# A change to a kernel

A Trainium2 kernel in raw Bass. Each change is traced through the code before it is run; then its result is given, and at the end why.

## The inputs

From the reference program:

~~~python
D_MODEL = 1024
BATCH = 1
SEQ = 256
DEPTH = 2
CTX_LEN = 256
GRID_W = 64
HEAD_DIM = 64
SSM_WIDTH = 512
SSM_GROUP = 16
SSM_GROUPS = SSM_WIDTH // SSM_GROUP
SSM_STATE = 64
DT_MIN = 0.001
DT_MAX = 0.1
GQA_HEADS = 8
GQA_KV_HEADS = 2
GQA_WIDTH = GQA_HEADS * HEAD_DIM
GQA_KV_WIDTH = GQA_KV_HEADS * HEAD_DIM
NA_HEADS = 8
NA_WIDTH = NA_HEADS * HEAD_DIM
NA_WIN_H = 8
NA_WIN_W = 16
Q_BLOCK = 128
ROPE_BASE = 10000.0
N_BRANCH = 3
IN_WIDTHS = (SSM_WIDTH, GQA_WIDTH, GQA_KV_WIDTH, GQA_KV_WIDTH, NA_WIDTH, NA_WIDTH, NA_WIDTH, N_BRANCH * D_MODEL)
IN_WIDTH = sum(IN_WIDTHS)
N_EXPERTS = 16
N_EXPERT_GROUPS = 4
EXPERTS_PER_GROUP = N_EXPERTS // N_EXPERT_GROUPS
TOP_K = 2
EXPERT_FF = 512
NORM_EPS = 1e-6
kernel_name = "hybrid_s5_gqa_natten_moe_dit"
~~~

The reference program's inputs, by name, type and shape:

~~~text
x: float32 [1, 256, 1024]
c: float32 [1, 1024]
ctx: float32 [1, 256, 1024]
c_ctx: float32 [1024]
w_mod: float32 [2, 1024, 6144]
b_mod: float32 [2, 6144]
norm1_g: float32 [2, 1024]
norm2_g: float32 [2, 1024]
w_in: float32 [2, 1024, 5888]
ssm_lam_re: float32 [2, 2, 32, 64]
ssm_lam_im: float32 [2, 2, 32, 64]
ssm_log_dt: float32 [2, 2, 32]
ssm_b_re: float32 [2, 2, 32, 64, 16]
ssm_b_im: float32 [2, 2, 32, 64, 16]
ssm_c_re: float32 [2, 2, 32, 16, 64]
ssm_c_im: float32 [2, 2, 32, 16, 64]
ssm_d: float32 [2, 512]
ssm_w_glu: float32 [2, 512, 512]
gqa_q_norm_g: float32 [2, 64]
gqa_k_norm_g: float32 [2, 64]
na_rpb: float32 [2, 8, 15, 31]
w_branch: float32 [2, 3, 512, 1024]
w_out: float32 [2, 1024, 1024]
router_w: float32 [1024, 16]
router_b: float32 [16]
moe_w_gate: float32 [2, 16, 1024, 512]
moe_w_up: float32 [2, 16, 1024, 512]
moe_w_down: float32 [2, 16, 512, 1024]
final_norm_g: float32 [1024]
~~~

## The kernel

This version passes the check below. Parts that the changes do not touch are left out, as marked.

~~~python
import math
from contextlib import ExitStack
import numpy as np
import concourse.bass as bass
from concourse import mybir
F32 = mybir.dt.float32
ALU = mybir.AluOpType
ACT = mybir.ActivationFunctionType
AX = mybir.AxisListType
P = 128
D = 1024
KD = D // P
CTX, LAT = 256, 256
NTOK = CTX + LAT
LAYERS = 2
GRID_W = 64
# ... lines 17 to 19 left out
WID = 512
KW = WID // P
WIN_W = 16
RPB_ROWS, RPB_COLS = 15, 31
RPB_PAD = 2 * GRID_W - 1
NGRP, GRP, NST = 32, 16, 64
STEP = P // GRP
NCH = NTOK // STEP
NCC = CTX // STEP
GQ = 4
NQ = NGRP // GQ
NPOS = 2 * STEP + 1
NEXP, EGRP = 16, 4
KF = 4
EPS = 1e-6
FAR = 1e30
ROUND = 12582912.0
SLOT = 2048
RING = 6
# ... lines 39 to 46 left out
S = []
for _parts in PARTS:
# ... lines 49 to 51 left out
        _at += _n
    _s["moe"] = _at
# ... lines 54 to 61 stand in the diff
        out[name] = slice(at, at + n)
        at += n
    return out, at
MISC, N_MISC = columns(("bmod", 48), ("n1", KD), ("n2", KD), ("qg", 1), ("kg", 1))
SSM, N_SSM = columns(("lre", NGRP), ("lim", NGRP), ("ldt", NGRP), ("bre", NGRP * GRP), ("bim", NGRP * GRP),
                     ("cre", NGRP * GRP), ("cim", NGRP * GRP))
# ... lines 68 to 79 stand in the diff
            for br in range(2) for i in range(KW) for half in range(2)
            for q0 in range(0 if layer == 0 else CTX, NTOK, P)]
LAG = 3
# ... lines 83 to 122 left out
class Link:
    def __init__(self, eng, sem):
        self.eng, self.sem, self.n = eng, sem, 0
    def __call__(self, ins, more=0):
        self.n += 1
        ins.then_inc(self.sem, 1)
        self.eng.wait_ge(self.sem, self.n + more)
def spread(ap, axis, n):
    v = ap.unsqueeze(axis)
    shape = list(v.shape)
    shape[axis] = n
    return v.broadcast_to(shape)
def backbone(nc, xT, wpack, misc, ssm, dskip, rpb, const, late, outT):
    ctx = ExitStack()
    with ctx:
        def sb(name, shape):
            return ctx.enter_context(nc.sbuf_tensor(name, shape, F32))
        def sem(name):
            return ctx.enter_context(nc.semaphore(name))
        def sems(name, n):
# ... lines 143 to 148 stand in the diff
        con = sb("con", [P, N_CON])
        mis = sb("mis", [P, LAYERS, N_MISC])
        qa = sb("qa", [P, KW, NTOK])
        ka = sb("ka", [P, NTOK])
        va = sb("va", [P, NTOK // P, P])
        qn = sb("qn", [P, KW, NTOK])
        kn = sb("kn", [P, KW, NTOK])
        vn = sb("vn", [P, NTOK // P, WID])
# ... lines 157 to 159 left out
        mrow = sb("mrow", [P, 512])
        rstd = sb("rstd", [P, NTOK])
        qsq = sb("qsq", [P, NTOK])
        qrs = rstd
# ... lines 164 to 170 stand in the diff
            n = int(np.prod(shape))
            assert start + n <= ARENA, (start, shape)
            v = arena[0:parts, start:start + n]
            if len(shape) > 1:
                names = "abcd"[:len(shape)]
                v = v.rearrange(f"p ({' '.join(names)}) -> p {' '.join(names)}", **dict(zip(names, shape)))
            return v, start + n
# ... lines 178 to 194 left out
        zs, _ = cut(SSM["bre"].start, [GQ, (NPOS - 2) * GRP], parts=GRP)
# ... lines 196 to 202 left out
        probs, a5 = cut(a4, [LAG + 1, NTOK])
        pt, a5 = cut(a5, [2, NTOK // P, P])
        yt, a5 = cut(a5, [KW, STEP * NCH])
        z, a5 = cut(a5, [KW, NTOK])
        mg, _ = cut(a3, [KD, NTOK])
# ... lines 208 to 229 stand in the diff
        tile_full, tile_free = sems("tile_full", BANKS), sems("tile_free", BANKS)
        turn_full, turn_free = sems("turn_full", 2), sems("turn_free", 2)
        out_full, out_free = sems("out_full", 2), sems("out_free", 2)
        dve_link, act_link, pool_link = sem("dve_link"), sem("act_link"), sem("pool_link")
        csil_zero, csil_done, mod_done = sem("csil_zero"), sem("csil_done"), sem("mod_done")
        sq_done, root_done, hx_done, h_done = sem("sq_done"), sem("root_done"), sem("hx_done"), sem("h_done")
        ssm_in = sem("ssm_in")
        u_out, ug_in, y_out, y_in = sem("u_out"), sem("ug_in"), sem("y_out"), sem("y_in")
        wm_done, scan_done = sem("wm_done"), sem("scan_done")
        trig_in, trig_out = sem("trig_in"), sem("trig_out")
        pow_done, cp_done, zd_done, tm_in = sem("pow_done"), sem("cp_done"), sem("zd_done"), sem("tm_in")
        qsq_done, qroot_done, qnorm_done, rope_done = (
            sem("qsq_done"), sem("qroot_done"), sem("qnorm_done"), sem("rope_done"))
        bias_in, bias_done = sem("bias_in"), sem("bias_done")
        max_done, inv_done, prob_done = sem("max_done"), sem("inv_done"), sem("prob_done")
# ... lines 245 to 260 stand in the diff
        def s_(name):
            return sm[:, SSM[name]]
        def bank(job):
            return tile_ps[:, JOB[job] % BANKS, :]
        def wait_full(eng, job, beyond=0):
            n = JOB[job]
            eng.wait_ge(tile_full[n % BANKS], n // BANKS + 1 + beyond)
        def wait_taken(eng, job, beyond=0):
            n = JOB[job]
            eng.wait_ge(tile_free[n % BANKS], n // BANKS + 1 + beyond)
        def wait_bank(pe, job, beyond=0):
# ... lines 272 to 276 left out
        def free(job, ins):
            ins.then_inc(tile_free[JOB[job] % BANKS], 1)
# ... lines 279 to 303 stand in the diff
            sp.dma_start(con[:], const_dram).then_inc(const_in, 16)
            sp.dma_start(mis[:], misc.rearrange("l p n -> p l n")).then_inc(const_in, 16)
            sp.dma_start(x[:], xT.rearrange("(k p) n -> p k n", p=P)).then_inc(const_in, 16)
            def load(dst, arrived, n):
                src = wpack[n] if isinstance(n, int) else wpack[bass.ds(n, 1)].rearrange("a p n -> (a p) n")
                sp.dma_start(dst, src).then_inc(arrived, 16)
# ... lines 310 to 316 stand in the diff
                    for n in range(RING):
                        sp.wait_ge(slot_used, (i - 1) * RING + (base + n + 1))
                        load(ring[:, n, :], slot_in[n], i * RING + (first + n))
                for n in range(n_static // RING * RING, n_static):
                    sp.wait_ge(slot_used, base + n - RING + 1)
                    load(ring[:, n % RING, :], slot_in[n % RING], first + n)
                for n in range(RING):
                    held = (n_static - 1 - n) // RING * RING + n
                    sp.wait_ge(slot_used, base + held + 1)
                    load(ring[:, n, :], slot_in[n], first + n_static + n)
                for o in range(2):
                    sp.wait_ge(out_free[o], (l + 1) * KW)
                sp.wait_ge(glu_done, (l + 1) * KW)
# ... lines 330 to 341 stand in the diff
            sp.wait_ge(stored, 16 * KD)
        @block.tensor
        def _(pe):
            def mm(out, lhsT, rhs, start=True, stop=True):
                return nc.tensor.matmul(out, lhsT, rhs, start=start, stop=stop)
            def slot(l, n, parts=KD):
                pe.wait_ge(slot_in[n % RING], 16 * (loads_before(l, n % RING) + n // RING + 1))
# ... lines 349 to 370 left out
            def modulation(l, n, first_slot, at, release=1):
                job = (l, "mr", n)
                wait_bank(pe, job)
                for half in range(2):
                    w = slot(at, first_slot + half, 4)
                    for k in range(4):
                        ins = mm(bank(job)[32 * k:32 * k + 32, :], csil[:, 4 * half + k, :], w[:, k, :],
                                 half == 0, half == 1)
                        if k == 0 and (release or half):
                            ins.then_inc(slot_used, 1 if half else release)
# ... lines 381 to 388 left out
            def projection(job, c0):
                l, kind, m = (*job, 0)[:3]
                at = S[l]
# ... lines 392 to 407 left out
            for l in range(LAYERS):
                c0 = 0 if l == 0 else CTX
                at = S[l]
# ... lines 411 to 489 left out
                for n in range(len(us) + LAG + 1):
                    if n < len(us):
                        br, i, half, q0, nk = us[n]
# ... lines 493 to 526 left out
                for hf in range(2):
                    for b in range(3):
                        n = at["mix"] + (hf * 3 + b) * 3
                        for m in range(KW):
                            w = slot(l, n + (0 if m < 2 else 2))
                            first = hf + b == 0
# ... lines 533 to 548 left out
                tiles = range(c0 // P, NTOK // P)
# ... lines 550 to 560 left out
                pe.wait_ge(chosen, l + 1)
# ... lines 562 to 564 left out
                for t in tiles:
                    product(job, [(c("model_mean"), pick[:, s]) for s in tiles if s < t] +
                            [(lat_[:, LATE["before"]], pick[:, t])],
                            bank(job)[:, t * NEXP:(t + 1) * NEXP], 0, t == tiles[0], False)
                product(job, [(c("model_mean"), pick[:, t]) for t in tiles], bank(job)[:, 64:64 + NEXP], 0, False)
# ... lines 570 to 633 stand in the diff
            A = nc.scalar.activation
            link = Link(act, act_link)
            def copy(job, out, src):
                wait_full(act, job)
                free(job, nc.scalar.copy(out, src))
            def squares(nn, c0, ready):
                for k in range(KD):
                    ready(k)
                    A(h[:, k, c0:], x[:, k, c0:], ACT.Square).then_inc(sq_done, 1)
            def root(nn, job, c0):
                wait_taken(act, job)
                A(rstd[:, c0:], rstd[:, c0:], ACT.Sqrt).then_inc(root_done, 1)
# ... lines 646 to 653 left out
            def copy_rows(l, n):
                at = mod_order.index((l, n))
                if at:
                    wait_full(act, (*mod_order[at - 1][:1], "mc", mod_order[at - 1][1]))
                copy((l, "mr", n), mrow[:], bank((l, "mr", n)))
            def copy_projection(job, c0):
                l, kind, m = (*job, 0)[:3]
# ... lines 661 to 673 left out
            def trigonometry(l):
                act.wait_ge(ssm_in, 32 * (l + 1))
                A(t8[:, 0], s_("ldt"), ACT.Exp).then_inc(trig_out, 1)
                act.wait_ge(trig_in, 2 * l + 1)
                A(t8[:, 1], t8[:, 1], ACT.Exp).then_inc(trig_out, 1)
                act.wait_ge(trig_in, 2 * l + 2)
                A(t8[:, 4], t8[:, 2], ACT.Sin).then_inc(trig_out, 1)
                A(t8[:, 5], t8[:, 2], ACT.Sin, scale=0.5).then_inc(trig_out, 1)
# ... lines 682 to 689 left out
            def head_squares(l, m, c0):
                t = c0 if m < KW else 0
                src = qa[:, m, t:] if m < KW else ka[:, t:]
                if m == 0:
                    for i in range(KW):
                        wait_taken(act, (l, "qa", i))
# ... lines 696 to 698 left out
                A(qsq[:, t:], src, ACT.Square).then_inc(qsq_done, 1)
            act.wait_ge(const_in, 48)
            act.wait_ge(csil_zero, 1)
            A(csil[:, :, 0:2], c("c").rearrange("p (k s) -> p k s", s=2), ACT.Silu).then_inc(csil_done, 1)
# ... lines 703 to 709 stand in the diff
                if l == 0:
# ... lines 711 to 737 left out
                for q in range(NQ + 1):
# ... lines 739 to 753 left out
                    if q <= KW:
                        t = c0 if q < KW else 0
                        wait_taken(act, (l, "qk_ms", q))
                        A(qrs[:, t:], qrs[:, t:], ACT.Sqrt).then_inc(qroot_done, 1)
# ... lines 758 to 767 left out
                for n in range(len(us) + LAG + 2):
# ... lines 769 to 785 left out
                    if B >= 0 and us[B][2:4] == (1, NTOK - P):
# ... lines 787 to 789 left out
                        nc.scalar.copy(bo[1 + br][:, i, c0:], out_ps[:, O % 2, c0:]).then_inc(out_free[O % 2], 1)
# ... lines 791 to 796 left out
                act.dma_start(lat_, late).then_inc(late_in, 16)
# ... lines 798 to 815 left out
                A(rt[:, 3, c0 // P:], rt[:, 2, c0 // P:], ACT.Exp).then_inc(re_done, 1)
# ... lines 817 to 845 stand in the diff
            job = (l, "st", q)
            gs = slice(q * GQ, (q + 1) * GQ)
# ... lines 848 to 853 left out
        def _(dve):
            link = Link(dve, dve_link)
            TT, TS, STT, CP = dve.tensor_tensor, dve.tensor_scalar, dve.scalar_tensor_tensor, dve.tensor_copy
            def discretise(l):
# ... lines 858 to 867 left out
                TS(th, th, PI_BELOW, -PI_BELOW, ALU.min, ALU.max).then_inc(trig_in, 1)
# ... lines 869 to 922 left out
                CP(a8s[:, 1, 1], a8i).then_inc(pow_done, 1)
# ... lines 924 to 932 left out
            def route(l, c0):
                t0 = c0 // P
                T = NTOK // P - t0
                R = lambda k, n=NEXP: rt[:, k, t0:, 0:n]
# ... lines 937 to 939 left out
                def first_max(out, src, n, m, tmp):
                    link(dve.tensor_reduce(col(m), src, AX.X, ALU.max))
                    link(TT(R(tmp, n), src, wide(col(m), n), ALU.is_equal))
                    iota = spread(c("iota")[:, 0:n], 1, T)
                    link(STT(R(tmp, n), R(tmp, n), -64.0, iota, ALU.mult, ALU.add))
                    link(dve.tensor_reduce(col(m), R(tmp, n), AX.X, ALU.min))
                    link(TT(out, R(tmp, n), wide(col(m), n), ALU.is_equal))
# ... lines 947 to 951 left out
                TT(R(2), R(0), wide(col(1), NEXP), ALU.subtract).then_inc(rl_done, 1)
# ... lines 953 to 958 left out
                one = lambda e: s4[:, :, :, e]
# ... lines 960 to 969 left out
                first_max(Q(16), Q(15), EGRP, 17, 18)
                in_g = spread(Q(16), 3, EGRP)
                r19 = R(19).rearrange("p t (g e) -> p t g e", e=EGRP)
                r20 = R(20).rearrange("p t (g e) -> p t g e", e=EGRP)
# ... lines 974 to 1012 stand in the diff
                v = mods[:, l].rearrange("p a k s -> p (a k) s")[:, 4 * n:4 * n + 4]
                wait_full(dve, job)
                free(job, TT(v, bank(job)[:, 0:8].rearrange("p (t s) -> p t s", s=2),
                             spread(mis[:, l, MISC["bmod"]][:, 4 * n:4 * n + 4], 2, 2), ALU.add))
# ... lines 1017 to 1024 left out
            for l in range(LAYERS):
                c0 = 0 if l == 0 else CTX
                segs = range(c0 // CTX, 2)
                ms = lambda k: mis[:, l, MISC[k]]
                mod = mods[:, l]
# ... lines 1030 to 1043 left out
                for q in range(NQ):
# ... lines 1045 to 1054 left out
                    TT(wm[:, 1], wm[:, 1], wtmp, ALU.add).then_inc(wm_done, 1)
# ... lines 1056 to 1059 left out
                for i in range(NCH):
                    now, nxt = st[:, :, :, i], st[:, :, :, i + 1]
# ... lines 1062 to 1094 left out
                for n in range(len(us) + LAG + 1):
                    if n < len(us):
                        br, i, half, q0, nk = us[n]
# ... lines 1098 to 1123 left out
                for n, (hf, b, m) in enumerate((hf, b, m) for hf in range(2) for b in range(3) for m in range(KW)):
# ... lines 1125 to 1130 left out
                    else:
# ... lines 1132 to 1140 left out
                        TT(out, out, v, ALU.add).then_inc(mix_done, 1)
# ... lines 1142 to 1150 left out
                    wait_taken(dve, (l, "wo", m))
                rms(2 * l + 1, (l, "ms2"), c0)
# ... lines 1153 to 1185 stand in the diff
                    .then_inc(fin_done, 1)
        @block.gpsimd
        def _(pool):
            link = Link(pool, pool_link)
            TT = pool.tensor_tensor
            pool.memset(csil[:], 0.0).then_inc(csil_zero, 1)
            pool.wait_ge(const_in, 48)
            for l in range(LAYERS):
                pool.wait_ge(pow_done, l + 1)
                wait_full(pool, (l, "st", NQ - 1))
                wait_full(pool, (l, "wt", NQ - 1, 1))
                cre, cim = (s_(k).rearrange("p (g h) -> p g h", h=GRP) for k in ("cre", "cim"))
                for q in range(NQ):
# ... lines 1199 to 1206 left out
                    link(TT(o0, o0, ctmp, ALU.add))
                    link(TT(o1, pv[1], cv[0], ALU.mult))
# ... lines 1209 to 1214 stand in the diff
                        pool.wait_ge(bias_in, 16 * GRID_H ** 2 * (l + 1))
                        for qt in range(2):
                            b = bias[:, qt].rearrange("p h r c -> p (h r) c")
                            TT(b, b, spread(c("far_cols"), 1, HEADS * GRID_H), ALU.add).then_inc(bias_done, 1)
                    N, nk = n_before[l] + n, us[n][4]
# ... lines 1220 to 1225 stand in the diff
    out[:, CON["head_mean"]] = np.kron(np.eye(P // HD), np.full((HD, HD), 1 / HD))
    out[:, CON["model_mean"]] = 1 / D
# ... lines 1228 to 1242 left out
    first = np.clip(cq - WIN_W // 2, 0, GRID_W - WIN_W)
# ... lines 1244 to 1251 left out
def pack_weights(w_mod, w_in, ssm_w_glu, w_branch, w_out, moe_w_gate, moe_w_up, moe_w_down):
    def by_col(w):
        n = w.shape[1] // 256
        return w.reshape(KD, P, n, 256).transpose(2, 1, 0, 3).reshape(n, P, SLOT)
    def by_half(w):
        n = w.shape[1] // 512
        return w.reshape(KW, P, n, 512).transpose(2, 1, 0, 3).reshape(n, P, SLOT)
# ... lines 1259 to 1262 left out
    slots = []
    for l in range(LAYERS):
# ... lines 1265 to 1271 left out
        branch = [by_half(w_branch[l, 0]), by_half(w_branch[l, 1][pair]), by_half(w_branch[l, 2])]
        for hf in range(2):
            for b in range(3):
# ... lines 1275 to 1281 stand in the diff
           ssm_lam_re, ssm_lam_im, ssm_log_dt, ssm_b_re, ssm_b_im, ssm_c_re, ssm_c_im,
           ssm_d, ssm_w_glu, gqa_q_norm_g, gqa_k_norm_g, na_rpb, w_branch, w_out,
           router_w, router_b, moe_w_gate, moe_w_up, moe_w_down, final_norm_g):
# ... lines 1285 to 1291 left out
    tiles = lambda v: np.asarray(v).reshape(LAYERS, -1, P).transpose(0, 2, 1)
# ... lines 1293 to 1307 left out
    rpb[..., side:side + RPB_COLS] = na_rpb
    lay["rpb"] = np.repeat(rpb[:, :, :, None, :], GRID_W, 3)
# ... lines 1310 to 1316 stand in the diff
    for name, a in lay.items():
        arrays[f"in_{name}"] = np.ascontiguousarray(a)
        args.append(nc.dram_tensor(f"in_{name}", a.shape, F32, kind="ExternalInput").ap())
# ... lines 1320 to 1323 left out
~~~

## The check

Each version is built for the chip and then run in the instruction-level simulator with its race detector on. The run must end, and the outputs must be finite and agree with the reference within bounds. A version can fail by a data race, a semaphore race, a deadlock, NaN or inf, wrong values, a read of memory that it has not written, or a refusal by the build. The simulator fills memory that was never written with NaN and refuses most reads of bytes that still belong to an earlier tile.

## Change 1, to the kernel above

~~~diff
--- before.py
+++ after.py
@@ -54,8 +54,14 @@
     S.append(_s)
 FIRST = [sum(S[k]["moe"] + NEXP * RING for k in range(l)) for l in range(LAYERS)]
 USED = [sum(S[k]["moe"] for k in range(l)) for l in range(LAYERS)]
-TURNS = NEXP // 2
-BS = 128
+BS = 64
+MAXBLK = 32
+SHELVES = 3
+def shelf(e):
+    if e == NEXP - 1:
+        return 1, NEXP // SHELVES
+    return e % SHELVES, e // SHELVES
+ON_RING = sum(shelf(e)[0] == 0 for e in range(NEXP))
 def columns(*sizes):
     at, out = 0, {}
     for name, n in sizes:
@@ -68,12 +74,13 @@
 CON, N_CON = columns(("ident", P), ("head_mean", P), ("model_mean", P), ("rot", P), ("cos", LAT), ("sin", LAT),
                      ("iota", NEXP), ("far_cols", GRID_W), ("rw", KD * NEXP), ("rb", NEXP), ("fg", KD),
                      ("c", 2 * KD), ("rows", 2))
-LATE, N_LATE = columns(("before", P), ("slots", NTOK))
+LATE, N_LATE = columns(("before", P))
 TWO_PI_1 = 6.28125
 TWO_PI_2 = float(np.float32(2 * math.pi - TWO_PI_1))
 TWO_PI_3 = 2 * math.pi - TWO_PI_1 - TWO_PI_2
 PI_BELOW = 3.1415925
-R_PICK, R_SLOT, R_SHARE = 0, 22, 23
+R_PICK, R_FIRST, R_SECOND, R_SHARE = 0, 21, 22, 23
+R_ROW, R_PART = 9, 4
 BANKS = 4
 def attention_units(layer):
     return [(br, i, half, q0, CTX if q0 < CTX else NTOK)
@@ -143,6 +150,8 @@
             return [sem(f"{name}{i}") for i in range(n)]
         u_dram = nc.dram_tensor("u_scratch", [WID, STEP, NCH], F32, kind="Internal").ap()
         y_dram = nc.dram_tensor("y_scratch", [WID, STEP, NCH], F32, kind="Internal").ap()
+        sorted_in = nc.dram_tensor("sorted_in", [MAXBLK * BS, D], F32, kind="Internal").ap()
+        sorted_out = nc.dram_tensor("sorted_out", [MAXBLK * BS, D], F32, kind="Internal").ap()
         x = sb("x", [P, KD, NTOK])
         h = sb("h", [P, KD, NTOK])
         ring = sb("ring", [P, RING, SLOT])
@@ -164,7 +173,8 @@
         qrt = sb("qrt", [P, LAT])
         qg8 = sb("qg8", [P, 1])
         smx = sb("smx", [P, 3, 64])
-        tab = ctx.enter_context(nc.sbuf_tensor("tab", [P, 2 * NEXP + 1], mybir.dt.int32))
+        tab = ctx.enter_context(nc.sbuf_tensor("tab", [P, NEXP + 1], mybir.dt.int32))
+        rows = ctx.enter_context(nc.sbuf_tensor("rows", [P, 2, NTOK // P], mybir.dt.int32))
         ARENA = 19264
         arena = sb("arena", [P, ARENA])
         def cut(start, shape, parts=P):
@@ -208,22 +218,27 @@
         sig, a6 = cut(a4, [2, NTOK])
         prod, a6 = cut(a6, [2, NTOK])
         lat_, _ = cut(a5 - 2 * KW * NTOK, [N_LATE])
-        ht, a7 = cut(0, [NTOK // P, D])
-        rt, a7 = cut(a7, [24, NTOK // P, NEXP])
-        sel, a7 = cut(a7, [NTOK // P, BS])
-        selw, a7 = cut(a7, [NTOK // P, BS])
-        hs, a7 = cut(a7, [KD, BS])
-        sg, a7 = cut(a7, [KF, BS])
-        hid, a7 = cut(a7, [KF, BS])
-        yT, a7 = cut(a7, [KD, BS])
-        ys, a7 = cut(a7, [D])
-        sw, a7 = cut(a7, [NTOK])
-        assert a7 <= a5 - 2 * KW * NTOK and a5 - 2 * KW * NTOK + N_LATE <= ARENA - 2 * SLOT
-        twin = [v[:].rearrange("p k n -> p (k n)") for v in (qa, qn, kn, vn)]
+        rt, a7 = cut(0, [24, NTOK // P, NEXP])
+        hrow, a7 = cut(a7, [D], parts=BS)
+        hsT, a7 = cut(a7, [KD, BS])
+        hid, a7 = cut(a7, [WID], parts=BS)
+        hidT, a7 = cut(a7, [KF, BS])
+        ysb, a7 = cut(a7, [WID])
+        third = ARENA - 6 * SLOT
+        assert a7 <= third
+        ht, _ = cut(third, [NTOK // P, D])
+        flat = lambda v: v[:].rearrange("p k n -> p (k n)")
+        twin = [flat(v) for v in (qa, qn, kn, vn)]
         twin += [arena[:, ARENA - k * SLOT:ARENA - (k - 1) * SLOT] for k in (2, 1)]
+        rest = [arena[:, third + k * SLOT:third + (k + 1) * SLOT] for k in range(4)]
+        rest += [flat(h)[:, k * SLOT:(k + 1) * SLOT] for k in range(2)]
+        pair_rows = [[twin[t][:, j * D:(j + 1) * D] for t in range(NTOK // P)] for j in range(2)]
         tile_ps = ctx.enter_context(nc.psum_tensor("tile_ps", [P, BANKS, 512], F32))
         turn_ps = ctx.enter_context(nc.psum_tensor("turn_ps", [P, 2, 512], F32))
         out_ps = ctx.enter_context(nc.psum_tensor("out_ps", [P, 2, 512], F32))
+        gu_bank = [tile_ps[:, 0, 0:256], turn_ps[:, 0, 0:256]]
+        hid_bank = [tile_ps[:, 2, 0:2 * BS], turn_ps[:, 1, 0:2 * BS]]
+        rows_bank, y_bank = tile_ps[:, 1, :], tile_ps[:, 3, :]
         const_in = sem("const_in")
         slot_in = sems("slot_in", RING)
         slot_used = sem("slot_used")
@@ -245,16 +260,16 @@
         gelu_done, glu_done, mix_done = sem("gelu_done"), sem("glu_done"), sem("mix_done")
         rl_done, re_done, chosen, route_done, late_in = (
             sem("rl_done"), sem("re_done"), sem("chosen"), sem("route_done"), sem("late_in"))
-        twin_in = sems("twin_in", RING)
+        twin_in, rest_in = sems("twin_in", RING), sems("rest_in", RING)
+        spread_out, filled = sem("spread_out"), sem("filled")
         per_block = lambda name: [sem(f"{name}_{l}") for l in range(LAYERS)]
-        eq_done, sel_done = per_block("eq_done"), per_block("sel_done")
-        gather_full, hs_done = per_block("gather_full"), per_block("hs_done")
+        hrow_in, turned_in, hsT_done = per_block("hrow_in"), per_block("turned_in"), per_block("hsT_done")
         gu_full, sg_done, hid_done = per_block("gu_full"), per_block("sg_done"), per_block("hid_done")
-        down_full, yT_done = per_block("down_full"), per_block("yT_done")
-        yt_full, ys_done = per_block("yt_full"), per_block("ys_done")
-        w_full, sw_done = per_block("w_full"), per_block("sw_done")
-        add_full = [sems(f"add_full{l}_", 2) for l in range(LAYERS)]
-        add_done = [sems(f"add_done{l}_", 2) for l in range(LAYERS)]
+        turned_hid, hidT_done = per_block("turned_hid"), per_block("hidT_done")
+        down_full, y_taken, rows_out = per_block("down_full"), per_block("y_taken"), per_block("rows_out")
+        rows_in = sems("rows_in", NTOK // P)
+        half_sum, pair_sum, turned_sum, moe_done = (
+            sem("half_sum"), sem("pair_sum"), sem("turned_sum"), sem("moe_done"))
         fin_done, stored = sem("fin_done"), sem("stored")
         def c(name):
             return con[:, CON[name]]
@@ -279,25 +294,24 @@
         def static_loads(l, p):
             return (S[l]["moe"] - 1 - p) // RING + 1
         def loads_before(l, p):
-            return sum(static_loads(k, p) + TURNS for k in range(l))
+            return sum(static_loads(k, p) + ON_RING for k in range(l))
         def before(eng, e):
-            return eng.value_load(tab[0:1, e:e + 1] if isinstance(e, int) else tab[0:1, bass.ds(e, 1)],
-                                  min_val=0, max_val=NEXP + 2 * NTOK // BS)
-        def each_block(eng, i, odd, body):
-            base = before(eng, i * 2 + odd)
-            count = eng.value_load(tab[0:1, bass.ds(i * 2 + (odd + NEXP + 1), 1)], min_val=1, max_val=NTOK // BS)
-            with eng.Fori(0, count) as b:
-                body(b, base + b)
-        def wait_added(eng, l):
-            total = before(eng, NEXP)
-            for o in range(2):
-                eng.wait_ge(add_done[l][o], total * 4 + 5)
+            return eng.value_load(tab[0:1, e:e + 1], min_val=min(e, 1) * e, max_val=MAXBLK - 1)
+        def shelf_slots(e):
+            return (ring_slots, twin, rest)[shelf(e)[0]]
+        def shelf_in(l, e, n):
+            on, turn = shelf(e)
+            if on == 0:
+                return slot_in[n], 16 * (loads_before(l, n) + static_loads(l, n) + turn + 1)
+            per_layer = sum(shelf(k)[0] == on for k in range(NEXP))
+            return (twin_in, rest_in)[on - 1][n], 16 * (l * per_layer + turn + 1)
+        ring_slots = [ring[:, n, :] for n in range(RING)]
         const_dram = const
         units = [attention_units(l) for l in range(LAYERS)]
         mod_order = [(k[0], k[2]) for k in JOB if k[1:2] == ("mr",)]
         n_before = [0, len(units[0])]
         n_lat = [sum(u[0] == 1 and u[3] >= CTX for u in us) for us in units]
-        LOADS = 4
+        n_spread = [2 * NTOK // P, 2 * NTOK // P + 2 * LAT // P]
         block = ctx.enter_context(nc.Block())
         @block.sync
         def _(sp):
@@ -310,7 +324,7 @@
             for l in range(LAYERS):
                 first, n_static, base = FIRST[l], S[l]["moe"], USED[l]
                 if l:
-                    sp.wait_ge(down_full[l - 1], before(sp, NEXP - 1) * 2)
+                    sp.wait_ge(down_full[l - 1], before(sp, NEXP - SHELVES) * 2)
                 for n in range(RING):
                     load(ring[:, n, :], slot_in[n], first + n)
                 with sp.Fori(1, n_static // RING) as i:
@@ -330,12 +344,16 @@
                 for n in range(RING):
                     load(twin[n], twin_in[n], first + n_static + RING + n)
                 sp.wait_ge(route_done, l + 1)
-                with sp.Fori(1, TURNS) as i:
-                    for odd in range(2):
-                        sp.wait_ge(down_full[l], before(sp, i * 2 + (odd - 1)) * 2)
-                        for n in range(RING):
-                            load(twin[n] if odd else ring[:, n, :], (twin_in if odd else slot_in)[n],
-                                 i * (2 * RING) + (first + n_static + odd * RING + n))
+                sp.wait_ge(spread_out, 16 * n_spread[l])
+                for e in range(2, NEXP):
+                    if e >= SHELVES:
+                        last = before(sp, e - 1 if e == NEXP - 1 else e - SHELVES + 1)
+                    for n in range(RING):
+                        if e >= SHELVES and n == 0:
+                            sp.wait_ge(gu_full[l], last * 4)
+                        if e >= SHELVES and n == 4:
+                            sp.wait_ge(down_full[l], last * 2)
+                        load(shelf_slots(e)[n], shelf_in(l, e, n)[0], first + n_static + e * RING + n)
             for m in range(KD):
                 sp.wait_ge(fin_done, m + 1)
                 sp.dma_start(outT[m * P:(m + 1) * P, :], h[:, m, CTX:]).then_inc(stored, 16)
@@ -570,64 +588,68 @@
                 for j in [(l, "rank")] + [(l, "ht", t, n) for t in tiles for n in range(2)]:
                     wait_taken(pe, j)
                 pe.wait_ge(route_done, l + 1)
-                def turn_outputs(r):
-                    for o in range(2):
-                        pe.wait_ge(add_done[l][o], r * 4 + 1)
-                    pe.wait_ge(yT_done[l], r * 2 + 2)
-                    for m in range(KD):
-                        ins = nc.tensor.transpose(turn_ps[:, m // 4, (m % 4) * P:(m % 4 + 1) * P], yT[:, m, :],
-                                                  c("ident"))
-                    ins.then_inc(yt_full[l], 1)
-                def add_outputs(r):
-                    pe.wait_ge(ys_done[l], r + 1)
-                    for m in range(KD):
-                        pe.wait_ge(add_done[l][m % 2], r * 4 + (m // 2 + 1))
-                        mm(turn_ps[:, m % 2, c0:], ys[:, m * P:(m + 1) * P], sw[:, c0:])\
-                            .then_inc(add_full[l][m % 2], 1)
-                def block_products(w, b, r):
-                    pe.wait_ge(sw_done[l], r + 1)
-                    pe.wait_ge(sel_done[l], r + 1)
+                def turn_rows(ks):
+                    for k in ks:
+                        ins = nc.tensor.transpose(rows_bank[:, k * BS:(k + 1) * BS], hrow[:, k * P:(k + 1) * P],
+                                                  c("ident")[0:BS, 0:BS])
+                    return ins
+                def turn_hidden(half):
+                    for f in (0, 1):
+                        ins = nc.tensor.transpose(hid_bank[half][:, f * BS:(f + 1) * BS],
+                                                  hid[:, (2 * half + f) * P:(2 * half + f + 1) * P],
+                                                  c("ident")[0:BS, 0:BS])
+                    ins.then_inc(turned_hid[l], 1)
+                def arrived(e, n):
+                    pe.wait_ge(*shelf_in(l, e, n))
+                    return shelf_slots(e)[n]
+                def gate_up(e, r, half):
+                    wg, wu = (arrived(e, half * 2 + n).rearrange("p (k n) -> p k n", k=KD) for n in range(2))
                     for k in range(KD):
-                        for t in tiles:
-                            ins = mm(tile_ps[:, k // 4, (k % 4) * BS:(k % 4 + 1) * BS],
-                                     ht[:, t, k * P:(k + 1) * P], sel[:, t], t == tiles[0], t == tiles[-1])
-                        if k % 4 == 3:
-                            ins.then_inc(gather_full[l], 1)
-                    turn_outputs(r)
-                    pe.wait_ge(hs_done[l], r * 2 + 2)
-                    for f in range(2 * KF):
-                        wf = w[2 * (f % KF // 2) + f // KF].rearrange("p (k n) -> p k n", k=KD)
-                        for k in range(KD):
-                            ins = mm(tile_ps[:, 2 + f // KF, (f % KF) * BS:(f % KF + 1) * BS],
-                                     wf[:, k, (f % 2) * P:(f % 2 + 1) * P], hs[:, k], k == 0, k == KD - 1)
-                        if f % KF == KF - 1:
-                            ins.then_inc(gu_full[l], 1)
-                    add_outputs(r)
-                    for t in tiles:
-                        ins = nc.tensor.transpose(tile_ps[:, 0, t * P:(t + 1) * P], selw[:, t], c("ident"))
-                    ins.then_inc(w_full[l], 1)
-                    pe.wait_ge(hid_done[l], r + 1)
-                    for m in range(KD):
-                        wd = w[4 + m // 4].rearrange("p (k n) -> p k n", k=KF)
-                        for k in range(KF):
-                            ins = mm(out_ps[:, m // 4, (m % 4) * BS:(m % 4 + 1) * BS],
-                                     wd[:, k, (m % 4) * P:(m % 4 + 1) * P], hid[:, k], k == 0, k == KF - 1)
-                        if m % 4 == 3:
-                            ins.then_inc(down_full[l], 1)
-                with pe.Fori(0, TURNS) as i:
-                    for odd in range(2):
-                        for n in range(RING):
-                            if odd:
-                                pe.wait_ge(twin_in[n], i * 16 + 16 * (l * TURNS + 1))
-                            else:
-                                pe.wait_ge(slot_in[n], i * 16 + 16 * (loads_before(l, n) + static_loads(l, n) + 1))
-                        w = twin if odd else [ring[:, n, :] for n in range(RING)]
-                        each_block(pe, i, odd, lambda b, r: block_products(w, b, r))
-                total = before(pe, NEXP)
-                turn_outputs(total)
-                add_outputs(total)
-                for o in range(2):
-                    pe.wait_ge(add_done[l][o], total * 4 + 5)
+                        if half == 1 and k == KD - 1:
+                            pe.wait_ge(hrow_in[l], r * 16 + 32)
+                        g = mm(gu_bank[half][BS:P], hsT[:, k], wg[:, k], k == 0, k == KD - 1)
+                        if half == 1 and k == KD - 1:
+                            pe.wait_ge(hid_done[l], r * 2 + 1)
+                        u = mm(gu_bank[half][0:BS], hsT[:, k], wu[:, k], k == 0, k == KD - 1)
+                    g.then_inc(gu_full[l], 1)
+                    u.then_inc(gu_full[l], 1)
+                def down(e, r, half):
+                    wd = arrived(e, 4 + half).rearrange("p (k n) -> p k n", k=2)
+                    pe.wait_ge(hidT_done[l], r * 2 + (half + 1))
+                    for f in range(2):
+                        for n in range(2):
+                            if (half, f, n) == (0, 1, 1):
+                                pe.wait_ge(hid_done[l], r * 2 + 2)
+                            ins = mm(y_bank[n * BS:(n + 1) * BS], hidT[:, 2 * half + f],
+                                     wd[:, f, n * 512:(n + 1) * 512], half + f == 0, half + f == 2)
+                            if half + f == 2:
+                                ins.then_inc(down_full[l], 1)
+                pe.wait_ge(hrow_in[l], 16)
+                turn_rows(range(KD)).then_inc(turned_in[l], 1)
+                now = 0
+                for e in range(NEXP):
+                    after = before(pe, e + 1)
+                    with pe.Fori(now, after) as r:
+                        pe.wait_ge(hsT_done[l], r + 1)
+                        gate_up(e, r, 0)
+                        gate_up(e, r, 1)
+                        turn_hidden(0)
+                        turn_rows(range(4))
+                        pe.wait_ge(y_taken[l], r + 1)
+                        down(e, r, 0)
+                        turn_hidden(1)
+                        turn_rows(range(4, KD)).then_inc(turned_in[l], 1)
+                        down(e, r, 1)
+                    now = after
+                for n, t in enumerate(tiles):
+                    at = l * NTOK // P + n
+                    pe.wait_ge(pair_sum, at + 1)
+                    if n >= 2:
+                        pe.wait_ge(moe_done, l * NTOK // P + n - 1)
+                    for k in range(KD):
+                        ins = nc.tensor.transpose((turn_ps, out_ps)[n % 2][:, k // 4, k % 4 * P:(k % 4 + 1) * P],
+                                                  pair_rows[1][t][:, k * P:(k + 1) * P], c("ident"))
+                    ins.then_inc(turned_sum, 1)
             mean_square((LAYERS, "ms"), 2 * LAYERS, CTX)
         @block.scalar
         def _(act):
@@ -703,7 +725,7 @@
             for l in range(LAYERS):
                 c0 = 0 if l == 0 else CTX
                 if l:
-                    wait_added(act, l - 1)
+                    act.wait_ge(moe_done, NTOK // P)
                 act.dma_start(sm, ssm[l]).then_inc(ssm_in, 16)
                 act.dma_start(dsk.rearrange("p a b -> p (a b)"), dskip[l]).then_inc(ssm_in, 16)
                 squares(2 * l, 0, lambda k: None)
@@ -817,29 +839,26 @@
                 for t in range(c0 // P, NTOK // P):
                     for n in range(2):
                         copy((l, "ht", t, n), ht[:, t, n * 512:(n + 1) * 512], bank((l, "ht", t, n)))
-                def copy_outputs(r):
-                    act.wait_ge(yt_full[l], r + 1)
-                    nc.scalar.copy(ys.rearrange("p (a n) -> p a n", a=2), turn_ps[:]).then_inc(ys_done[l], 1)
-                def block_copies(b, r):
+                act.wait_ge(route_done, l + 1)
+                with act.Fori(0, before(act, NEXP)) as r:
+                    for half in range(2):
+                        act.wait_ge(gu_full[l], r * 4 + (2 * half + 2))
+                        A(hid[:, half * 256:(half + 1) * 256], gu_bank[half][BS:P], ACT.Silu).then_inc(sg_done[l], 1)
+                    for half in range(2):
+                        act.wait_ge(turned_hid[l], r * 2 + (half + 1))
+                        nc.scalar.copy(hidT[:, 2 * half:2 * half + 2].rearrange("p k n -> p (k n)"), hid_bank[half])\
+                            .then_inc(hidT_done[l], 1)
+                    act.wait_ge(rows_out[l], r * 32 + 32)
+                    act.wait_ge(down_full[l], r * 2 + 2)
+                    nc.scalar.copy(ysb, y_bank).then_inc(y_taken[l], 1)
+                    act.wait_ge(y_taken[l], r + 2)
                     for n in range(2):
-                        act.wait_ge(gather_full[l], r * 2 + (n + 1))
-                        nc.scalar.copy(hs[:, 4 * n:4 * n + 4].rearrange("p k n -> p (k n)"), tile_ps[:, n, :])\
-                            .then_inc(hs_done[l], 1)
-                    copy_outputs(r)
-                    act.wait_ge(gu_full[l], r * 2 + 1)
-                    A(sg.rearrange("p k n -> p (k n)"), tile_ps[:, 2, :], ACT.Silu).then_inc(sg_done[l], 1)
-                    act.wait_ge(w_full[l], r + 2)
-                    nc.scalar.copy(sw[:, c0:], tile_ps[:, 0, c0:]).then_inc(sw_done[l], 1)
-                    for n in range(2):
-                        act.wait_ge(down_full[l], r * 2 + (n + 1))
-                        nc.scalar.copy(yT[:, 4 * n:4 * n + 4].rearrange("p k n -> p (k n)"), out_ps[:, n, :])\
-                            .then_inc(yT_done[l], 1)
-                act.wait_ge(route_done, l + 1)
-                with act.Fori(0, TURNS) as i:
-                    for odd in range(2):
-                        each_block(act, i, odd, block_copies)
-                copy_outputs(before(act, NEXP))
-            wait_added(act, LAYERS - 1)
+                        act.dma_start(sorted_out[bass.ds(r * BS, BS)][:, n * 512:(n + 1) * 512],
+                                      ysb[n * BS:(n + 1) * BS]).then_inc(rows_out[l], 16)
+                for n, t in enumerate(range(c0 // P, NTOK // P)):
+                    act.wait_ge(rows_in[t], 32 * (l + 1 if t >= CTX // P else 1))
+                    nc.scalar.mul(pair_rows[0][t], pair_rows[0][t], rt[:, R_PART, t, 0:1]).then_inc(half_sum, 1)
+            act.wait_ge(moe_done, (NTOK + LAT) // P)
             squares(2 * LAYERS, CTX, lambda k: None)
             root(2 * LAYERS, (LAYERS, "ms"), CTX)
         def into_steps(dve, link, l, q):
@@ -974,39 +993,43 @@
                 link(TS(r19, in_g, FAR, FAR, ALU.mult, ALU.subtract))
                 link(TT(r20, s4, in_g, ALU.mult))
                 link(TT(R(20), R(20), R(19), ALU.add))
-                first_max(R(21), R(20), NEXP, 17, 18)
-                link(STT(R(20), R(21), -3 * FAR, R(20), ALU.mult, ALU.add))
-                first_max(R(22), R(20), NEXP, 17, 18)
-                TT(R(R_PICK), R(21), R(22), ALU.add).then_inc(chosen, 1)
+                first_max(R(R_FIRST), R(20), NEXP, 17, 18)
+                link(STT(R(20), R(R_FIRST), -3 * FAR, R(20), ALU.mult, ALU.add))
+                first_max(R(R_SECOND), R(20), NEXP, 17, 18)
+                TT(R(R_PICK), R(R_FIRST), R(R_SECOND), ALU.add).then_inc(chosen, 1)
                 dve.wait_ge(chosen, l + 1)
                 link(TT(R(6), R(6), R(R_PICK), ALU.mult))
                 link(dve.tensor_reduce(col(4), R(6), AX.X, ALU.add))
                 link(dve.reciprocal(col(5), col(4)))
                 link(TT(R(R_SHARE), R(6), wide(col(5), NEXP), ALU.mult))
+                both = lambda k, n=NEXP: rt[:, k:k + 2, t0:, 0:n]
+                picks = both(R_FIRST)
+                for j in range(2):
+                    link(TT(R(7 + j), R(R_SHARE), R(R_FIRST + j), ALU.mult))
+                link(dve.tensor_reduce(both(R_PART, 1), both(7), AX.X, ALU.add))
                 job = (l, "rank")
                 wait_full(dve, job)
-                link(TS(R(R_SLOT), bank(job)[:, t0 * NEXP:(NTOK // P) * NEXP].rearrange("p (t e) -> p t e", e=NEXP),
-                        float(D), 1000.0, ALU.mult, ALU.add))
-                n_blk, total = rt[:, 1, 0, :], rt[:, 2, 0, :]
+                n_blk, total, base = rt[:, 1, 0, :], rt[:, 2, 0, :], rt[:, 11, 0, :]
+                link(TS(R(13), bank(job)[:, t0 * NEXP:(NTOK // P) * NEXP].rearrange("p (t e) -> p t e", e=NEXP),
+                        float(D), None, ALU.mult))
                 link(TS(n_blk, bank(job)[:, 64:64 + NEXP], D / BS, (BS - 1) / (2 * BS), ALU.mult, ALU.add))
                 free(job, TS(n_blk, n_blk, ROUND, None, ALU.add))
                 wait_taken(dve, job)
                 link(TS(n_blk, n_blk, ROUND, 1.0, ALU.subtract, ALU.max))
-                link(TT(R(R_SLOT), R(R_SLOT), R(R_PICK), ALU.mult))
-                link(TS(R(R_SLOT), R(R_SLOT), 1000.0, None, ALU.subtract))
                 ones = rt[:, 3, 0, :]
                 link(dve.memset(ones, 1.0))
                 link(dve.tensor_tensor_scan(total, ones, n_blk, 0.0, ALU.mult, ALU.add))
+                link(TT(base, total, n_blk, ALU.subtract))
+                link(TS(base, base, float(BS), None, ALU.mult))
+                link(TT(R(13), R(13), spread(base, 1, T), ALU.add))
+                for j in range(2):
+                    link(TT(R(7 + j), R(13), R(R_FIRST + j), ALU.mult))
+                link(dve.tensor_reduce(both(R_ROW, 1), both(7), AX.X, ALU.add))
+                link(CP(rows[:, :, t0:], rt[:, R_ROW:R_ROW + 2, t0:, 0]))
                 link(dve.memset(tab[:, 0:1], 0))
-                link(CP(tab[:, 1:NEXP + 1], total))
-                link(CP(tab[:, NEXP + 1:], n_blk))
-                for n in range(2):
-                    dve.memset(yT[:, 4 * n:4 * n + 4], 0.0).then_inc(yT_done[l], 1)
-                dve.memset(sw, 0.0).then_inc(sw_done[l], 1)
-                dve.memset(sel[:, 0], 0.0).then_inc(w_full[l], 1)
-                dve.memset(sel[:, 1], 0.0).then_inc(add_done[l][0], 1)
-                dve.memset(sel[:, 2], 0.0).then_inc(add_done[l][1], 1)
-                dve.memset(sel[:, 3], 0.0).then_inc(route_done, 1)
+                dve.memset(rt[:, 20, 0], 0.0).then_inc(rows_out[l], 32)
+                dve.memset(rt[:, 20, 1], 0.0).then_inc(y_taken[l], 1)
+                CP(tab[:, 1:NEXP + 1], total).then_inc(route_done, 1)
                 dve.wait_ge(route_done, l + 1)
             def modulation_block(l, n):
                 job = (l, "mc", n)
@@ -1153,33 +1176,34 @@
                 normalise(2 * l + 1, c0)
                 route(l, c0)
                 T = (NTOK - c0) // P
-                S = lambda v: v[:, c0 // P:]
-                def add_outputs(r):
-                    for m in range(KD):
-                        dve.wait_ge(add_full[l][m % 2], r * 4 + (m // 2 + 1))
-                        for s in segs:
-                            t = slice(s * CTX, (s + 1) * CTX)
-                            ins = STT(x[:, m, t], turn_ps[:, m % 2, t], mod[:, 5, m, s:s + 1], x[:, m, t],
-                                      ALU.mult, ALU.add)
-                        ins.then_inc(add_done[l][m % 2], 1)
-                def block_steps(e, b, r):
-                    one = lambda k: rt[:, k, c0 // P:, bass.ds(e, 1)].broadcast_to([P, T, BS])
-                    slots = spread(lat_[:, bass.ds(b * BS + LATE["slots"].start, BS)], 1, T)
-                    dve.wait_ge(w_full[l], r + 1)
-                    TT(S(sel), slots, one(R_SLOT), ALU.is_equal).then_inc(eq_done[l], 1)
-                    dve.wait_ge(eq_done[l], r + 1)
-                    TT(S(selw), S(sel), one(R_SHARE), ALU.mult).then_inc(sel_done[l], 1)
-                    dve.wait_ge(sg_done[l], r + 1)
-                    dve.wait_ge(gu_full[l], r * 2 + 2)
-                    TT(hid.rearrange("p k n -> p (k n)"), tile_ps[:, 3, :],
-                       sg.rearrange("p k n -> p (k n)"), ALU.mult).then_inc(hid_done[l], 1)
-                    add_outputs(r)
-                with dve.Fori(0, TURNS) as i:
-                    for odd in range(2):
-                        e = i * 2 + odd
-                        each_block(dve, i, odd, lambda b, r: block_steps(e, b, r))
-                add_outputs(before(dve, NEXP))
-                wait_added(dve, l)
+                def copy_rows_in(r):
+                    dve.wait_ge(turned_in[l], r + 1)
+                    CP(hsT.rearrange("p k n -> p (k n)"), rows_bank).then_inc(hsT_done[l], 1)
+                copy_rows_in(0)
+                with dve.Fori(0, before(dve, NEXP)) as r:
+                    for half in range(2):
+                        dve.wait_ge(sg_done[l], r * 2 + (half + 1))
+                        v = hid[:, half * 256:(half + 1) * 256]
+                        TT(v, gu_bank[half][0:BS], v, ALU.mult).then_inc(hid_done[l], 1)
+                    copy_rows_in(r + 1)
+                def add_rows(n):
+                    at = l * NTOK // P + n
+                    t = c0 // P + n
+                    dve.wait_ge(turned_sum, at + 1)
+                    for k in range(KD):
+                        xt = x[:, k, t * P:(t + 1) * P]
+                        ins = STT(xt, (turn_ps, out_ps)[n % 2][:, k // 4, k % 4 * P:(k % 4 + 1) * P],
+                                  mod[:, 5, k, t * P // CTX:t * P // CTX + 1], xt, ALU.mult, ALU.add)
+                    ins.then_inc(moe_done, 1)
+                for n in range(T):
+                    t = c0 // P + n
+                    dve.wait_ge(half_sum, l * NTOK // P + n + 1)
+                    STT(pair_rows[1][t], pair_rows[1][t], rt[:, R_PART + 1, t, 0:1], pair_rows[0][t],
+                        ALU.mult, ALU.add).then_inc(pair_sum, 1)
+                    if n:
+                        add_rows(n - 1)
+                add_rows(T - 1)
+                dve.wait_ge(moe_done, l * NTOK // P + T)
             rms(2 * LAYERS, (LAYERS, "ms"), CTX)
             for k in range(KD):
                 STT(h[:, k, CTX:], x[:, k, CTX:], c("fg")[:, k:k + 1], rstd[:, CTX:], ALU.mult, ALU.mult)\
@@ -1209,6 +1233,9 @@
                     link(TT(ctmp, pv[0], cv[1], ALU.mult))
                     TT(o1, o1, ctmp, ALU.subtract).then_inc(cp_done, 1)
                     pool.wait_ge(cp_done, l * NQ + q + 1)
+                if l == 0:
+                    pool.dma_start(sorted_in, wpack[0:MAXBLK * BS * D // (P * SLOT)]
+                                   .rearrange("n p (a d) -> (n p a) d", d=D)).then_inc(filled, 16)
                 us = units[l]
                 for n in range(len(us)):
                     if n == 3 * len(us) // 8:
@@ -1220,6 +1247,30 @@
                     pool.wait_ge(inv_done, N + 1)
                     v = probs[:, N % (LAG + 1), 0:nk]
                     pool.tensor_scalar(v, v, smx[:, 2, N % 64:N % 64 + 1], None, ALU.mult).then_inc(prob_done, 1)
+                c0 = 0 if l == 0 else CTX
+                tiles = range(c0 // P, NTOK // P)
+                pool.wait_ge(filled, 16)
+                pool.wait_ge(route_done, l + 1)
+                for t in tiles:
+                    for n in range(2):
+                        wait_taken(pool, (l, "ht", t, n))
+                    for j in range(2):
+                        pool.indirect_dma_start(sorted_in, bass.IndirectOffsetOnAxis(ap=rows[:, j, t:t + 1], axis=0),
+                                                ht[:, t, :], None).then_inc(spread_out, 16)
+                pool.wait_ge(spread_out, 16 * n_spread[l])
+                n_blocks = before(pool, NEXP)
+                pool.dma_start(hrow, sorted_in[0:BS]).then_inc(hrow_in[l], 16)
+                with pool.Fori(1, n_blocks + 1) as r:
+                    pool.wait_ge(turned_in[l], r)
+                    pool.dma_start(hrow, sorted_in[bass.ds(r * BS, BS)]).then_inc(hrow_in[l], 16)
+                pool.wait_ge(hrow_in[l], n_blocks * 16 + 16)
+                pool.wait_ge(rows_out[l], n_blocks * 32 + 32)
+                TT(rt[:, 20, 2, 0:1], rt[:, R_ROW, c0 // P, 0:1], rt[:, R_ROW + 1, c0 // P, 0:1], ALU.add)
+                for t in tiles:
+                    for j in range(2):
+                        pool.indirect_dma_start(pair_rows[j][t], None, sorted_out,
+                                                bass.IndirectOffsetOnAxis(ap=rows[:, j, t:t + 1], axis=0))\
+                            .then_inc(rows_in[t], 16)
 def constants(c, c_ctx, router_w, router_b, final_norm_g):
     out = np.zeros((P, N_CON), np.float32)
     out[:, CON["ident"]] = np.eye(P)
@@ -1275,7 +1326,8 @@
                 slots += [gates[b][2 * hf:2 * hf + 1], branch[b][hf:hf + 1], gates[b][2 * hf + 1:2 * hf + 2]]
         slots.append(by_col(w_out[l]))
         for e in range(NEXP):
-            g, u, d = by_col(moe_w_gate[l, e]), by_col(moe_w_up[l, e]), by_half(moe_w_down[l, e])
+            g, u = by_col(moe_w_gate[l, e]), by_col(moe_w_up[l, e])
+            d = moe_w_down[l, e].reshape(2, 2, P, D).transpose(0, 2, 1, 3).reshape(2, P, SLOT)
             slots += [g[0:1], u[0:1], g[1:2], u[1:2], d]
     return np.concatenate(slots)
 def kernel(x, c, ctx, c_ctx, w_mod, b_mod, norm1_g, norm2_g, w_in,
@@ -1310,7 +1362,6 @@
     lay["const"] = constants(*(np.asarray(v) for v in (c, c_ctx, router_w, router_b, final_norm_g)))
     late = np.zeros((P, N_LATE), f32)
     late[:, LATE["before"]] = np.triu(np.ones((P, P)), 1) / D
-    late[:, LATE["slots"]] = np.arange(NTOK)
     lay["late"] = late
     nc = bacc.Bacc("TRN2", target_bir_lowering=False, num_devices=1)
     arrays, args = {}, []
~~~

### Trace

**Step 1. The hunks, in order.**
- Constants: BS 128 to 64, MAXBLK 32, three shelves, ON_RING; "slots" leaves LATE; new `rt` row indices.
- DRAM scratch `sorted_in`, `sorted_out`, each [2048, 1024]; `tab` 17 ints, new `rows` [P,2,4] int32.
- Arena: `rt` at 0, then `hrow`, `hsT`, `hid`, `hidT`, `ysb`; `ht` at `third`; `rest` over arena and `h`; `pair_rows` over `twin`; PSUM aliases.
- Semaphores replaced; `before` is rewritten, `shelf_in` and `n_spread` are new.
- sp: loads for 16 experts on three shelves.
- PE: row transposes, gate/up, down, final transposes.
- ACT: silu, `hidT`, `ysb`, stores, half sums.
- DVE: row numbers, `hsT`, `hid`, adds to `x`.
- GpSimd: fill, scatter, `hrow` loads, gather. Host: down weights repacked.

**Step 2. Block counts and table.** Can the blocks exceed the scratch? `n_blk` rounds cnt/64 + 63/128: cnt 1 gives 0.508 → 1, 64 gives 1.492 → 1, 65 gives 1.508 → 2, and zero is raised to 1. With 1024 picks over 16 experts the worst sum is 16 + floor(1008/64) = 31. `max_val=MAXBLK - 1` is 31, and the prefetch of block 31 ends at row 2048, the size of `sorted_in`. This fits exactly.

**Step 3. Row numbers.** `TS(R(13), ... float(D), None, ALU.mult)` turns the rank into an exact integer. `base = (total - n_blk) * 64`; each pick selects one column through `R(R_FIRST + j)`, and the reduction fills `rt[:, 9:11]`. `both(R_PART, 1)` overwrites columns 4 and 5 only after `R(R_SHARE)` is linked. `rows` is written before `route_done`. Rows are distinct per expert and rank, so no scatter index repeats. `R(13)`, row 11 and rows 7 to 10 do not meet `R_PICK`, 21, 22 or 23.

**Step 4. Arena.** rt 1536, hrow to 2560, hsT 3072, hid 3584, hidT 3840, ysb 4352; `third` = 19264 − 12288 = 6976. `ht` spans 6976 to 11072. The old assertion put `lat_` at or above 11264, so `ht` and `lat_` are apart. Earlier owners of 0 to 1536: `rt` starts after `wait_taken(dve, (l, "wo", m))` and `rms`, when the mixing inputs have been consumed. Some cuts are left out.

**Step 5. Shelves.** Ring experts are 0,3,6,9,12; twin 1,4,7,10,13,15; rest 2,5,8,11,14. ON_RING = 5, and twin turns are 0 to 5, since 15 gets 16//3 = 5. For e=3, `last = before(sp, 1)`: expert 0 finished. For e=14, `before(sp, 12)`: expert 11. For e=15, `before(sp, 14)`: expert 13. All are the previous holder of the shelf. Slots 0–3 wait `gu_full` ≥ 4·last, and 4–5 wait `down_full` ≥ 2·last. Each block gives four and two (only half=1, f=1 increments). Layer 1's ring waits `before(sp, 13)`, the end of expert 12.

**Step 6. Does `rest` overwrite live data?** It covers `ht`, `lat_` and `h`. sp waits `route_done` and `spread_out` 16·n_spread: 8 DMAs, then 12 in total. The scatter follows `wait_taken(pool, (l, "ht", t, n))`, so `h` and `ht` are consumed by then; `lat_` ended with the rank job. Closed.

**Step 7. PE loop, r=0.** `hrow_in` ≥ 16, eight transposes of [64,128] fill 8·64 = 512 columns of `rows_bank`, `turned_in` = 1; DVE copies, `hsT_done` = 1. Gate writes partitions 64–127 and up 0–63 of one bank. The Trainium skill's PSUM page says groups in different quadrants of one bank are independent, so both starts are safe. ACT waits `gu_full` 2, then `sg_done`, then DVE multiplies: the readers of the bank are serial. PE's last `u` of half 1 waits `hid_done` 1, reachable from half 0 alone. The `hrow_in` 32 wait needs load 1, issued at `turned_in` ≥ 1. No cycle.

`turn_hidden(0)` follows `hid_done` 1; `turn_hidden(1)` follows `hid_done` 2 inside `down(e, r, 0)`. `hidT_done` 1 and 2 gate the products.

**Step 8. Middle trip r=5 and the last.** Bank reuse: tile bank 0 and turn bank 0 are free by `hid_done` 2r; `hid_bank` by `hidT_done` 2r; `rows_bank` by `hsT_done` 6; `y_bank` by `y_taken` 6, where DVE supplied the first 1. ACT rewrites `hidT` after `turned_hid` 11, which PE issues after trip 4's products; the Trainium skill's TensorE page has matmuls complete in program order. `ysb` waits `rows_out` 192 = 32 + 5·32. `hsT` is rewritten after `turned_in` 7, behind trip 5's gate/up. Last trip: n_blocks + 1 loads, GpSimd's loop reaching r = n_blocks, and PE needing 16·n_blocks + 16. Counts agree.

**Step 9. Operands and weights.** `d` becomes [half, p, f, D], matching `hidT[:, 2 * half + f]`. `y_bank` puts output columns 0–511 on partitions 0–63 and the rest on 64–127; the two stores place them so. The fill takes 2048·1024/(128·2048) = 8 slots, so padding rows are finite. GpSimd has no PSUM operand, and each DVE product has at most one PSUM input.

**Step 10. Gather and sum.** Gathers wait `rows_out` 32·n_blocks + 32, after the last `down_full`, so `twin` is free. Only assigned rows of `sorted_out` are read, all stored. `rows_in[t]` reaches 32, then 64 for tiles 2 and 3. PE waits `pair_sum`, transposes into `turn_ps`/`out_ps`, with reuse behind `moe_done` n−1. `moe_done` totals 4, then 6; ACT and DVE wait these values. Layer 1's PE cannot reuse banks early, since `pair_sum` follows every `ysb` copy and DVE's last `copy_rows_in`.

**Step 11. The unsignalled GpSimd add.** `TT(rt[:, 20, 2, 0:1], ...)` carries no increment, and layer 1's `act.dma_start(sm, ssm[l])` may reuse those bytes. Could they race? ACT's load waits `moe_done` 4, reached through gathers issued behind this add on the same engine. Those gathers have their descriptors generated by the Q7 cores, and the DMA completes later; but the Trainium skill warns that consecutive Pool instructions are no barrier between cores. The issue chain favours order without proving completion; a small race risk remains.

**Step 12. Scatter concurrency.** Several scatters into `sorted_in` are in flight together. Their rows are distinct, and every reader waits the total. A checker treating each scatter as the whole tensor would object; nothing printed shows that.

**Step 13. Weighing.** No certain fault emerged: the counters, banks and shelves agree on first, middle and last trips. The riskiest new access is the gather into `pair_rows` over weights, closed by `pool.wait_ge(rows_out[l], n_blocks * 32 + 32)`. Remaining doubt lies in the unsignalled add and the overlapping scatters, both data races if real. The forecast is a pass.

Verdict before the run: it passes the check (chance of passing: 74 in 100).

### Result

The version failed with a data race.

~~~text
RaceCondition: Single-core race (core 0)
WRITE(arena) without proper synchronization with prior op READ(arena) which is Pool instruction #153, but this WRITE is only synchronized with Pool instructions through #121. The current op is SDMA packets on HWDGE queue of Activation (qActDynamicHW) engines 0,1,2,3,4,5,6,7,8,9,10,11,12,13,14,15 (#145 on engine 0).
Prior Instruction I-13145 :  PL TensorTensor wait:S[rows_out_0]>=R[Pool_tmp_13142] out=[dt.float32@arena_set+1312:[[19264, 128], [1, 1]]] in=[dt.float32@arena_set+576:[[19264, 128], [1, 1]], dt.float32@arena_set+640:[[19264, 128], [1, 1]]] op=AluOpType.add 
Current Instruction I-9027 : ACT DMACopy wait:S[moe_done]>=4 out=[dt.float32@arena_set:[[19264, 128], [1, 2144]]] in=[dt.float32@in_ssm_set+274432:[[2144, 128], [1, 2144]]] queue=qActDynamicHW mode=Copy oob_is_err=True cce_op=AluOpType.bypass single_packet=False ant_dge_precooked=True  update:S[ssm_in]+=16
~~~

## Why change 1 failed

Another version passed the same check. Against the failing version:

~~~diff
--- before.py
+++ after.py
@@ -173,6 +173,7 @@
         qrt = sb("qrt", [P, LAT])
         qg8 = sb("qg8", [P, 1])
         smx = sb("smx", [P, 3, 64])
+        own = sb("own", [P, 4])
         tab = ctx.enter_context(nc.sbuf_tensor("tab", [P, NEXP + 1], mybir.dt.int32))
         rows = ctx.enter_context(nc.sbuf_tensor("rows", [P, 2, NTOK // P], mybir.dt.int32))
         ARENA = 19264
@@ -840,6 +841,7 @@
                     for n in range(2):
                         copy((l, "ht", t, n), ht[:, t, n * 512:(n + 1) * 512], bank((l, "ht", t, n)))
                 act.wait_ge(route_done, l + 1)
+                act.wait_ge(filled, 32)
                 with act.Fori(0, before(act, NEXP)) as r:
                     for half in range(2):
                         act.wait_ge(gu_full[l], r * 4 + (2 * half + 2))
@@ -1213,6 +1215,7 @@
             link = Link(pool, pool_link)
             TT = pool.tensor_tensor
             pool.memset(csil[:], 0.0).then_inc(csil_zero, 1)
+            link(pool.memset(own[:], 0.0))
             pool.wait_ge(const_in, 48)
             for l in range(LAYERS):
                 pool.wait_ge(pow_done, l + 1)
@@ -1234,8 +1237,9 @@
                     TT(o1, o1, ctmp, ALU.subtract).then_inc(cp_done, 1)
                     pool.wait_ge(cp_done, l * NQ + q + 1)
                 if l == 0:
-                    pool.dma_start(sorted_in, wpack[0:MAXBLK * BS * D // (P * SLOT)]
-                                   .rearrange("n p (a d) -> (n p a) d", d=D)).then_inc(filled, 16)
+                    for v in (sorted_in, sorted_out):
+                        pool.dma_start(v, wpack[0:MAXBLK * BS * D // (P * SLOT)]
+                                       .rearrange("n p (a d) -> (n p a) d", d=D)).then_inc(filled, 16)
                 us = units[l]
                 for n in range(len(us)):
                     if n == 3 * len(us) // 8:
@@ -1249,7 +1253,7 @@
                     pool.tensor_scalar(v, v, smx[:, 2, N % 64:N % 64 + 1], None, ALU.mult).then_inc(prob_done, 1)
                 c0 = 0 if l == 0 else CTX
                 tiles = range(c0 // P, NTOK // P)
-                pool.wait_ge(filled, 16)
+                pool.wait_ge(filled, 32)
                 pool.wait_ge(route_done, l + 1)
                 for t in tiles:
                     for n in range(2):
@@ -1265,7 +1269,7 @@
                     pool.dma_start(hrow, sorted_in[bass.ds(r * BS, BS)]).then_inc(hrow_in[l], 16)
                 pool.wait_ge(hrow_in[l], n_blocks * 16 + 16)
                 pool.wait_ge(rows_out[l], n_blocks * 32 + 32)
-                TT(rt[:, 20, 2, 0:1], rt[:, R_ROW, c0 // P, 0:1], rt[:, R_ROW + 1, c0 // P, 0:1], ALU.add)
+                TT(own[:, 0:1], own[:, 1:2], own[:, 2:3], ALU.add)
                 for t in tiles:
                     for j in range(2):
                         pool.indirect_dma_start(pair_rows[j][t], None, sorted_out,
~~~

The deciding lines are `TT(rt[:, 20, 2, 0:1], rt[:, R_ROW, c0 // P, 0:1], ...)` on Pool, with no `then_inc`, and the later `act.dma_start(sm, ssm[l])`.

The message fits. With 64 floats per `rt` row, the add's inputs are at 9·64 = 576 and 10·64 = 640, and its output is at 20·64 + 2·16 = 1312. I-9027 writes floats 0 to 2143 of the arena, covering all three.

It waits `moe_done` ≥ 4. That count leads back through `turned_sum`, `pair_sum`, `half_sum` and `rows_in` to the gathers. They are issued after the add, but their increments report the gathers, not the add. The message therefore sees Pool only through #121, while the add is #153. The rule comes from the message, and the GPSIMD page agrees: completion gates what waits on the instruction's semaphore and does not hold back the next Pool instruction.

In the passing kernel no printed line has Pool touch `rt`.

The repair moves the add to `own`, a separate buffer that the printed lines touch only on Pool. The shared bytes are gone, so this is a cure though the add still signals nothing. The same diff also fills `sorted_out` and waits `filled` at 32; those lines touch neither the add's bytes nor its order against `sm`, and nothing printed shows whether the check needs them.

Whether a chip is harmed is unclear and not run: a late write at 1312 would land in layer 1's `cre`, but much work lies between.

The trace in hindsight. Step 11 found the very pair, then let it go: "The issue chain favours order without proving completion; a small race risk remains." It treated issue order as nearly enough and weighed likelihood on hardware, although the check asks whether a semaphore orders the accesses. The printed code settled it: the add has no increment, and behind it Pool's only increments on the way to `moe_done` are the gathers' `rows_in`, which report the gathers, not the add. Step 13's "No certain fault emerged" repeats the error.

Step 4 asked only about earlier owners of floats 0 to 1535 and never about the next one, `sm`.

Step 12's worry, several scatters in flight, also stands in the version that passed, so the checker accepts it; that settles nothing about a chip. The recounted numbers in steps 2, 4, 5, 8 and 9 hold.

To carry over. When an added Pool instruction touches a reused arena region and carries no increment, follow the next owner's wait back increment by increment and require one that follows that instruction's completion; a later Pool-issued DMA's semaphore did not count here.
